# Transformer block: window attention, pooling, convolution and top-two mixture of experts

A Trainium2 kernel in raw Bass, and a series of changes to it. Each change is traced through the code, then its result is given.

The kernel is written as one program per engine inside a block, with named semaphores for every hand-over between engines. Sync streams weights into three slots and later the expert weights, while Pool builds the relative bias through the DRAM scratch tensors `rpad` and `rwin` into `cuts[8]`, and adds it to the mask in `bm`. The Tensor engine fills PSUM banks in the order of `PLAN`, raising `psum_full`; the Scalar and Vector engines empty them and raise `evac_a` and `evac_d`. After attention, pooling and convolution are mixed back into `x`, the tokens are routed to 16 experts with capacities `CAP` and up to `MAXOV` overflow tiles, whose outputs go to `yd`. The last loop gathers two `yd` rows per token through `slot_u`, combines them and normalises the result for the output.

## The inputs

The reference program's inputs, by name, type and shape:

~~~text
x_prompt: float32 [1, 128, 1024]
x_sample: float32 [1, 512, 1024]
cache_k: float32 [1, 1, 256, 8, 64]
cache_v: float32 [1, 1, 256, 8, 64]
c: float32 [1, 1024]
c_ctx: float32 [1024]
w_ada: float32 [1, 1024, 6144]
b_ada: float32 [1, 6144]
norm1_g: float32 [1, 1024]
norm2_g: float32 [1, 1024]
w_in: float32 [1, 1024, 2304]
w_out: float32 [1, 1024, 1024]
rpb: float32 [1, 8, 15, 31]
pool_w: float32 [1, 4, 64, 64]
pool_scale: float32 [1, 256]
conv_w: float32 [1, 31, 256]
conv_b: float32 [1, 256]
conv_ln_g: float32 [1, 256]
conv_ln_b: float32 [1, 256]
conv_pw_w: float32 [1, 256, 256]
conv_pw_b: float32 [1, 256]
w_router: float32 [1024, 16]
b_router: float32 [16]
moe_w_gate: float32 [1, 16, 1024, 512]
moe_w_up: float32 [1, 16, 1024, 512]
moe_w_down: float32 [1, 16, 512, 1024]
final_g: float32 [1024]
~~~

## The kernel

This version passes the check below. Parts that the changes do not touch are left out, as marked.

~~~python
from contextlib import ExitStack
import numpy as np
import concourse.bass as bass
from concourse import mybir
from concourse.alu_op_type import AluOpType as ALU
ACT = mybir.ActivationFunctionType
F32 = mybir.dt.float32
U32 = mybir.dt.uint32
I32 = mybir.dt.int32
AX = mybir.AxisListType
P = 128
D = 1024
KD = D // P
NCTX = 128
NLAT = 512
NTOK = NLAT + NCTX
TT = NTOK // P
ROWS, COLS = 8, 64
G, GC = 8, 8
H, DH = 8, 64
DA = H * DH
PAST = 256
WR, WC = 8, 16
NE, NG, EPG = 16, 4, 4
DFF = 512
FC = DFF // P
TAPS = 31
HALO = TAPS // 2
EPS = 1e-6
NEG = -1e30
PADP = 8
LP = NLAT + 2 * PADP + NCTX + 2 * PADP
LC = NLAT + 2 * HALO + NCTX + 2 * HALO
CTXP = NLAT + 2 * PADP
CTXC = NLAT + 2 * HALO
NACC = LC - 2 * HALO
CAP = [P] * 6 + [96] * 6 + [64] * 4
VISIT = [0, 1, 12, 2, 6, 7, 13, 3, 8, 9, 14, 4, 10, 11, 5, 15]
def most_overflow():
    left, n = 2 * NTOK, 0
    for least in [c + 1 for c in sorted(CAP)] + [P] * (2 * NTOK // P):
        if left < least:
            return n
        left, n = left - least, n + 1
MAXOV = most_overflow()
MAXOV += MAXOV % 2
NT = NE + MAXOV + 2
BIG = NE + MAXOV
RING = 6
CW = [("ident", P), ("tri", P), ("ones", P), ("iota", P), ("tok", TT), ("tie", 16),
# ... lines 51 to 55 left out
CWID = _o
VR = [("c_ctx", 8), ("c", 8), ("norm1_g", 8), ("b_ada", 48)]
# ... lines 58 to 62 left out
NVEC = _o
# ... lines 64 to 67 left out
NCW = _o
def shape_constants():
    c = np.zeros((P, CWID), np.float32)
    def put(name, v):
        c[:, CO[name][0]:CO[name][1]] = v
# ... lines 73 to 141 left out
LAG = 2
PAIRS = 4 * H
STEPS = PAIRS + 6
BESIDE = {1: ("pw", 0), 2: ("pw", 1), 3: ("pwc",), 4: ("ada", 9), 5: ("adT", 9), 7: ("ada", 10), 8: ("adT", 10),
          10: ("ada", 11), 11: ("adT", 11), 18: ("modT",), PAIRS: ("Sc", 0), PAIRS + 1: ("Sc", 1), PAIRS + 4: ("wo", 0, 0)}
PLAN = fill_plan()
NTH = {key: n for n, (key, _) in enumerate(PLAN)}
ASIDE = {("ada", 1): 6, ("adT", 1): 7, ("ada", 3): 6, ("adT", 3): 7}
BANK = {key: ASIDE.get(key, n % RING) for key, n in NTH.items()}
WHO = {key: who for key, who in PLAN}
TURN = {key: sum(1 for k, w in PLAN[:n + 1] if w == who) for n, (key, who) in enumerate(PLAN)}
LAST = {3: ("pac",), 4: ("gc",), 0: ("qc",), 1: ("kc",), 2: ("vc",)}
ORDER = [("ada", 0), ("ada", 2), ("in", 3), ("ada", 1), ("ada", 3), ("in", 4), ("ada", 4), ("ada", 5), ("in", 0),
         ("ada", 6), ("in", 1), ("in", 2), ("ada", 7), ("ada", 8), ("ada", 9), ("ada", 10), ("ada", 11), ("out", 0),
         ("out", 1)]
SLOT = [0, 1, 2, 0, 1, 0, 1, 2, 1, 0, 2, 1, 0, 2, 1, 0, 2, 1, 0]
LOADS = [(key, key if key[0] == "ada" else LAST[key[1]] if key[0] == "in" else ("wo", TT - 1, 1)) for key in ORDER]
LOADNO = {key: n for n, (key, _) in enumerate(LOADS)}
NLOAD = len(LOADS)
BEFORE = [max([p for p in range(n) if SLOT[p] == SLOT[n]], default=None) for n in range(NLOAD)]
EVEN = SLOT[-3:]
EVEN_BASE = [SLOT.count(s) for s in EVEN]
def build(nc, t):
    ctx = ExitStack()
    def sb(name, shape, dt=F32):
        return ctx.enter_context(nc.sbuf_tensor(name, shape, dt))
    def sem(name):
        return ctx.enter_context(nc.semaphore(name))
    bank = [ctx.enter_context(nc.psum_tensor(f"bank{i}", [P, 512], F32)) for i in range(8)]
# ... lines 171 to 193 left out
    def K(name):
        return cst[:, CO[name][0]:CO[name][1]]
    def V(name):
        return (vecT if name in dict(VR) else cwT)[:, VO[name][0]:VO[name][0] + VO[name][1]]
# ... lines 198 to 246 left out
    S = {n: sem(n) for n in """cst_in vec_in cw_in small_in poolw_in cachek_in cachev_in rpb_in rpad_out rwin_out raw_in bc_in bc2_in
# ... lines 248 to 252 left out
        first_ready x2_ready ssq3_ready ms3_ready sqrt3_ready rms3_ready xn3_ready out_ready last_ready out_done
        zeros_ready zeros_out moe_stored over_stored gi_seen xg_seen gi_ready dve_chain pool_chain act_chain""".split()}
    w_slot = [sem(f"w_slot{i}") for i in range(3)]
    w_odd = [sem(f"w_odd{i}") for i in range(3)]
# ... lines 257 to 261 left out
    def chained(eng, name):
        n = [0]
        def link(ins):
            n[0] += 1
            ins.then_inc(S[name], 1)
            eng.wait_ge(S[name], n[0])
        return link
    def filled(eng, *key):
        eng.wait_ge(S["psum_full"], NTH[key] + 1)
        return bank[BANK[key]]
    def emptied(eng, *key):
        eng.wait_ge(S["evac_a" if WHO[key] == "A" else "evac_d"], TURN[key])
    def group(ap):
        return ap.rearrange("p (r g c) -> p g r c", r=ROWS, g=G)
    def ungroup(ap):
        return ap.rearrange("p (g r c) -> p g r c", r=ROWS, g=G)
    def ge(eng, s, n):
        if not (isinstance(n, int) and n <= 0):
            eng.wait_ge(S[s] if isinstance(s, str) else s, n)
    def over_tiles(eng, body, over_body=None):
        for n in range(NE):
            body(n // 2, n % 2)
        eng.wait_ge(S["oi_ready"], 1)
        more = eng.value_load(oi[0:1, 0:1], min_val=0, max_val=MAXOV)
        for b in range(2):
            with eng.If(more > b):
                (over_body or body)(NE // 2, b)
        with eng.If(more > 2):
            with eng.Fori(NE // 2 + 1, NE // 2 + MAXOV // 2) as i:
                for b in range(2):
                    with eng.If(more > i * 2 + (b - NE)):
                        (over_body or body)(i, b)
                eng.nop()
    def turn(i, b):
        return 2 * i + b if isinstance(i, int) else NE
    def place(n):
        return VISIT[n] if n < NE else n
    def cap(n):
        return CAP[VISIT[n]] if n < NE else P
    def pieces(n):
        return {P: 1, 96: 6, 64: 2}[cap(n)]
    def stored(b, n):
        return 16 * sum(pieces(m) for m in range(b, min(n, NE), 2))
    def y_stored(i, b):
        if isinstance(i, int):
            return stored(b, 2 * i + b) + 16 * max(0, i - NE // 2)
        return i * 16 + (stored(b, NE) - 16 * (NE // 2))
    block = ctx.enter_context(nc.Block())
    @block.sync
    def _(sp):
        sp.dma_start(cst[:, :], t["consts"]).then_inc(S["cst_in"], 16)
        for n, (key, _) in enumerate(LOADS):
            for i in range(TT) if n == 0 else ():
                if i < 4:
                    for g in range(2):
                        sp.dma_start(x[64 * g:64 * g + 64, i, :],
                                     t["x_sample"][0].rearrange("(r g c) d -> g r c d", r=ROWS, g=G)[2 * i + g]).then_inc(x_in[i], 16)
                else:
                    sp.dma_start(x[:, 4, :], t["x_prompt"][0]).then_inc(x_in[4], 16)
# ... lines 321 to 329 left out
                sp.wait_ge(S["psum_full"], NTH[LOADS[BEFORE[n]][1]] + 1)
            kind, j = key
            if kind == "ada":
                src = t["w_ada"][0].rearrange("(k p) n -> p k n", p=P)[:, :, 512 * j:512 * j + 512]
            elif kind == "in":
                src = t["w_in"][0].rearrange("(k p) n -> p k n", p=P)[:, :, 512 * j:min(512 * j + 512, 2304)]
            else:
                src = t["w_out"][0].rearrange("(k p) n -> p k n", p=P)[:, 4 * j:4 * j + 4, :]
            if n == 9:
                sp.wait_ge(S["zeros_ready"], 1)
                for q in range(NE, BIG):
                    sp.dma_start(t["yd"][q * P:(q + 1) * P, :], cuts[11]).then_inc(S["zeros_out"], 16)
                for q in range(NE):
                    if CAP[q] < P:
                        sp.dma_start(t["yd"][q * P + CAP[q]:(q + 1) * P, :], cuts[11][0:P - CAP[q], :]).then_inc(S["zeros_out"], 16)
            k, w = src.shape[1], src.shape[2]
            sp.dma_start(slots[:, SLOT[n], 0:k * w].rearrange("p (k n) -> p k n", k=k), src).then_inc(w_slot[SLOT[n]], 16)
        def expert(q, e):
            if q < 2:
                return t["moe_w_gate" if q == 0 else "moe_w_up"][0, e].rearrange("(p k) n -> p (k n)", k=KD)
            return t["moe_w_down"][0, e].rearrange("(k p) n -> p k n", p=P)
        def load(b, q, e):
            s = w_odd[q] if b else w_slot[EVEN[q]]
            dst = wset[b][q] if q < 2 else wset[b][q].rearrange("p (k n) -> p k n", k=FC)
            sp.dma_start(dst, expert(q, e)).then_inc(s, 16)
        for q in range(3):
            sp.wait_ge(S["psum_full"], NTH[LOADS[NLOAD - 3 + q][1]] + 1)
# ... lines 357 to 361 left out
        def store(b, tile):
            sp.wait_ge(S["y_evac_a"], tile + 1)
            sp.wait_ge(S["y_evac_d"], tile + 1)
            if not isinstance(tile, int) or cap(tile) == P:
                row = place(tile) * P if isinstance(tile, int) else tile * P
                sp.dma_start(t["yd"][bass.ds(row, P), :], yo[:, b, :]).then_inc(y_out[b], 16)
                return
            row = place(tile) * P
            for h in range(2):
                sp.dma_start(t["yd"][row:row + 64, 512 * h:512 * h + 512],
                             yo[64 * h:64 * h + 64, b, 0:512]).then_inc(y_out[b], 16)
            if cap(tile) == 96:
                for q in range(4):
                    sp.dma_start(t["yd"][row + 64:row + 96, 256 * q:256 * q + 256],
                                 yo[32 * q:32 * q + 32, b, 512:768]).then_inc(y_out[b], 16)
        for tile in range(NE - 2):
            b = tile % 2
            if tile == 0:
                sp.wait_ge(S["oi_ready"], 1)
            at_n = 1 + MAXOV + place(tile + 2) - 2
            e = sp.value_load(oi[0:1, at_n:at_n + 1], min_val=0, max_val=NE - 1)
            sp.wait_ge(S["gu_full"], tile * 2 + 1)
# ... lines 384 to 388 left out
            store(b, tile)
        more = sp.value_load(oi[0:1, 0:1], min_val=0, max_val=MAXOV)
        def load_more(b, tile, n):
            at_n = slice(n + 1, n + 2) if isinstance(n, int) else bass.ds(n + 1, 1)
# ... lines 393 to 412 left out
        with sp.If(more > 2):
            with sp.Fori(1, MAXOV // 2) as i:
                over_pair(i)
                sp.nop()
# ... lines 417 to 419 left out
        for c in range(TT):
            if c < TT - 1:
                sp.wait_ge(S["out_ready"], c + 1)
            else:
                sp.wait_ge(S["last_ready"], 1)
            if c < 4:
                for g in range(2):
                    sp.dma_start(t["y_sample"][0].rearrange("(r g c) d -> g r c d", r=ROWS, g=G)[2 * c + g],
                                 fy[64 * g:64 * g + 64, c, 1, :]).then_inc(S["out_done"], 16)
            else:
                sp.dma_start(t["y_prompt"][0], fy[:, c, 1, :]).then_inc(S["out_done"], 16)
        sp.wait_ge(S["out_done"], 16 * 9)
    @block.scalar
    def _(act):
        link = chained(act, "act_chain")
        sc = nc.scalar
        def evac(out, in_, func=ACT.Copy, last=True, **kw):
            ins = sc.activation(out, in_, func, **kw)
            if last:
                ins.then_inc(S["evac_a"], 1)
# ... lines 440 to 450 left out
        def ada(j):
            if j:
                filled(act, "adT", {2: 0, 1: 2, 3: 1}.get(j, j - 1))
            b = filled(act, "ada", j)
            evac(adr[:, :], b[:, 0:P])
        def adT(j):
            b = filled(act, "adT", j)
            evac(mod[:, j // 2, :, 4 * (j % 2):4 * (j % 2) + 4],
                 b[:, 0:P].rearrange("p (q s) -> p s q", q=4)[:, 0:2, :])
# ... lines 460 to 465 left out
        act.wait_ge(S["ms_ready"], 1)
        sc.activation(ss[:, 1, :], ss[:, 0, :], ACT.Sqrt).then_inc(S["sqrt_ready"], 1)
        for i in range(TT):
            b = filled(act, "xT", i, 0)
# ... lines 470 to 490 left out
        for m in range(4):
            b = filled(act, "q", m)
            evac(qT[:, m, 0:NLAT], b[:, :], scale=DH ** -0.5)
        b = filled(act, "qc")
        evac(qT[:, :, NLAT:NTOK], b[:, :].rearrange("p (m n) -> p m n", m=4), scale=DH ** -0.5)
        adT(5)
# ... lines 497 to 511 left out
        def swish():
            act.wait_ge(S["yn_ready"], 1)
            for m in range(2):
                for dst, src in ((sg[:, m, 0:NLAT], acc[:, m, 0:NLAT]),
                                 (sg[:, m, NLAT:NTOK], acc[:, m, CTXC:CTXC + NCTX])):
                    ins = sc.activation(dst, src, ACT.Silu, scale=V("conv_ln_g")[:, m:m + 1], bias=V("conv_ln_b")[:, m:m + 1])
            ins.then_inc(S["act_ready"], 1)
# ... lines 519 to 542 left out
        def pw(m):
            b = filled(act, "pw", m)
            evac(ungroup(mT[:, 6 + m, 0:NLAT]), group(b[:, :]), ACT.Identity, bias=V("conv_pw_b")[:, m:m + 1])
        def pwc():
            b = filled(act, "pwc")
            for m in range(2):
                evac(mT[:, 6 + m, NLAT:NTOK], b[:, m * P:(m + 1) * P], ACT.Identity, last=m == 1,
                     bias=V("conv_pw_b")[:, m:m + 1])
        def modT():
            b = filled(act, "modT")
            evac(mrow, b[0:64, 0:P])
        beside = {"pw": pw, "pwc": pwc, "ada": ada, "adT": adT, "modT": modT}
        def aT(i):
            b = filled(act, "aT", i)
            evac(mT[:, 0:4, i * P:(i + 1) * P], b[:, :].rearrange("p (m n) -> p m n", m=4))
        act.wait_ge(S["zeros_out"], 16 * (MAXOV + sum(c < P for c in CAP)))
        for i in range(STEPS):
            for u in (i, i + 1) if i < PAIRS and i % 2 == 0 else ():
                act.wait_ge(S["smax_done"], u + 1)
                b = filled(act, "S", u)
                nmx = st[:, 2, u:u + 1]
                sc.activation(pr[:, u % 4, 0:256], pr[:, u % 4, 0:256], ACT.Exp, bias=nmx)
                evac(pr[:, u % 4, 256:512], b[:, 256:512], ACT.Exp, bias=nmx)
            if i in BESIDE and BESIDE[i][0] in beside:
                beside[BESIDE[i][0]](*BESIDE[i][1:])
            if 2 <= i < PAIRS + 2:
                s = i - 2
                if s >= 2:
# ... lines 571 to 583 left out
        def rms2(i):
            emptied(act, "wo", i, 1)
            if i >= 1:
                act.wait_ge(S["ssq2_ready"], i)
            sc.activation(junk2, x[:, i, :], ACT.Square, accum_out=ss[:, 0, i:i + 1]).then_inc(S["ssq2_ready"], 1)
            act.wait_ge(S["ms2_ready"], i + 1)
            sc.activation(ss[:, 1, i:i + 1], ss[:, 0, i:i + 1], ACT.Sqrt).then_inc(S["sqrt2_ready"], 1)
        def h2_out_of_psum(i):
            for hf in range(2):
                b = filled(act, "hT", i, hf)
                evac(h2T[:, 4 * hf:4 * hf + 4, i * P:(i + 1) * P], b[:, :].rearrange("p (k n) -> p k n", k=4))
        rms2(0)
        aT(4)
        for i in range(1, TT + LAG):
# ... lines 598 to 601 left out
            if i >= LAG:
# ... lines 603 to 607 left out
                evac(rw[:, c * NE:(c + 1) * NE], b[:, 0:NE], ACT.Copy if c < TT - LAG else ACT.Sigmoid)
        def xt_out(i, b):
            c = cap(turn(i, b))
            act.wait_ge(S["xt_full"], i * 4 + (2 * b + 1))
            ge(act, "gu_full", i * 4 + (2 * b - 2))
            sc.activation(xt[:, b, 0:4, 0:c], bank[0][:, :].rearrange("p (k n) -> p k n", k=4)[:, :, 0:c],
                          ACT.Copy).then_inc(S["xt_evac_a"], 1)
        def tiles(i, b):
# ... lines 616 to 619 left out
            sc.activation(gs[:, b, 0:w], bank[2][:, 0:w], ACT.Silu).then_inc(S["silu_done"], 1)
            xt_out(i + b, 1 - b)
            act.wait_ge(S["hidT_full"], i * 4 + (2 * b + 1))
            ge(act, "y_full", i * 4 + (2 * b - 2))
# ... lines 624 to 628 left out
            sc.activation(yo[:, b, 0:w], bank[4][:, 0:w], ACT.Copy).then_inc(S["y_evac_a"], 1)
        xt_out(0, 0)
        over_tiles(act, tiles)
        def gate(c):
            act.wait_ge(fy_in[c], 32)
            sc.activation(fy[:, c, 0, :], fy[:, c, 0, :], ACT.Copy, scale=wts[:, 0, c:c + 1]).then_inc(S["first_ready"], 1)
        gate(0)
        gate(1)
        for d in range(TT):
            act.wait_ge(S["x2_ready"], d + 1)
            sc.activation(fy[:, d, 1, :], x[:, d, :], ACT.Square, accum_out=ss[:, 0, d:d + 1]).then_inc(S["ssq3_ready"], 1)
            if d + 2 < TT:
                gate(d + 2)
            act.wait_ge(S["ms3_ready"], d + 1)
            sc.activation(ss[:, 1, d:d + 1], ss[:, 0, d:d + 1], ACT.Sqrt).then_inc(S["sqrt3_ready"], 1)
            if d < TT - 1:
                act.wait_ge(S["rms3_ready"], d + 1)
                sc.activation(fy[:, d, 1, :], x[:, d, :], ACT.Copy, scale=ss[:, 2, d:d + 1]).then_inc(S["xn3_ready"], 1)
    @block.vector
    def _(dve):
        link = chained(dve, "dve_chain")
        v = nc.vector
        def evac(out, in_):
            v.tensor_copy(out, in_).then_inc(S["evac_d"], 1)
        b = filled(dve, "vec")
        evac(vecT[:, :], b[:, 0:NVEC])
        dve.wait_ge(S["ssq_ready"], 1)
        v.tensor_scalar(ss[:, 0, :], ss[:, 0, :], 1.0 / D, EPS, ALU.mult, ALU.add).then_inc(S["ms_ready"], 1)
        dve.wait_ge(S["sqrt_ready"], 1)
        link(v.reciprocal(ss[:, 2, :], ss[:, 1, :]))
        for i in range(TT):
            if i >= 2:
                filled(dve, "xT", i - 2, 1)
            v.tensor_scalar(xn[:, i % 2, :], x[:, i, :], ss[:, 2, i:i + 1], None, ALU.mult).then_inc(S["xn_ready"], 1)
            if i >= 1:
                b = filled(dve, "xT", i - 1, 1)
# ... lines 665 to 728 left out
        def add_mixed(i, hf):
            if (i, hf) == (0, 0):
                dve.wait_ge(S["bc_in"], 16 * 4)
            b = filled(dve, "wo", i, hf)
            cols = slice(512 * hf, 512 * hf + 512)
            link(v.tensor_tensor(b[:, :], b[:, :], bc[:, 0 if i < 4 else 1, cols], ALU.mult))
            v.tensor_tensor(x[:, i, cols], x[:, i, cols], b[:, :], ALU.add).then_inc(S["evac_d"], 1)
# ... lines 736 to 750 left out
        for i in range(TT):
# ... lines 752 to 757 left out
            dve.wait_ge(S["ssq2_ready"], i + 1)
            v.tensor_scalar(ss[:, 0, i:i + 1], ss[:, 0, i:i + 1], 1.0 / D, EPS, ALU.mult, ALU.add).then_inc(S["ms2_ready"], 1)
            dve.wait_ge(S["sqrt2_ready"], i + 1)
            link(v.reciprocal(ss[:, 2, i:i + 1], ss[:, 1, i:i + 1]))
            if i == 0:
                filled(dve, "aT", 4)
            if i == 4:
                dve.wait_ge(S["bc2_in"], 16 * 2)
            if i >= 2:
                dve.wait_ge(h2_out[i % 2], 16 * (i // 2))
                filled(dve, "hT", i - 2, 1)
            ins = v.scalar_tensor_tensor(h2[:, i % 2, :], x[:, i, :], ss[:, 2, i:i + 1],
                                         bc[:, 2, :] if i < 4 else bc2[:, 0, :], ALU.mult, ALU.mult)
            if i < TT - 1:
                ins.then_inc(S["hn_ready"], 1)
# ... lines 773 to 778 left out
        W = ra[:, 4736:5120]
# ... lines 780 to 783 left out
        def three(ap):
            return ap.rearrange("p (i e) -> p i e", i=TT)
# ... lines 786 to 825 left out
        def pick(dst, vals):
            w = two.rearrange("p (k i e) -> p k i e", k=2, i=TT)
            link(v.tensor_tensor(w, hot.rearrange("p k (i e) -> p k i e", i=TT),
                                 vals.unsqueeze(1).to_broadcast([P, 2, TT, NE]), ALU.mult))
            link(v.tensor_reduce(dst, w, AX.X, ALU.add))
        q10 = pb_[:, 0:160].rearrange("p (q k i) -> p q k i", q=16, k=2)
        ex, rk, ofs, jt, row, til, ov, tt_, sl = (q10[:, q] for q in range(9))
        room = re[:, 4096:5120]
        no_later = room[:, 592:848].rearrange("p (e f) -> p e f", f=NE)
        link(v.tensor_tensor(no_later, K("iota")[:, 0:NE].unsqueeze(1).to_broadcast([P, NE, NE]),
                             K("iota")[:, 0:NE].unsqueeze(2).to_broadcast([P, NE, NE]), ALU.is_le))
        b = filled(dve, "rank")
        rank, rows = cnt, misc[:, 0:NE]
        v.tensor_copy(rows, b[:, 2 * n:2 * n + NE])
        link(v.tensor_copy(rank, b[:, 0:n]))
        v.tensor_tensor(rank, rank, b[:, n:2 * n], ALU.add).then_inc(S["evac_d"], 1)
        emptied(dve, "rank")
        tab = room[:, 0:48].rearrange("p (t e) -> p t e", t=3)
        base, capy, off = tab[:, 0], tab[:, 1], tab[:, 2]
        key, excess, nov, upto, small = (room[:, o:o + NE] for o in (48, 64, 80, 96, 112))
        pairs = room[:, 128:128 + 196].rearrange("p (a b) -> p a b", a=14)
        order, late = base[:, 2:NE], small[:, 2:NE]
        link(v.memset(small, 0.0))
        link(v.tensor_copy(base[:, 0:2], K("iota")[:, 0:2]))
        link(v.scalar_tensor_tensor(key, rows, float(NE), K("iota")[:, 0:NE], ALU.mult, ALU.subtract))
        link(v.tensor_tensor(pairs, key[:, 2:NE].unsqueeze(1).to_broadcast([P, 14, 14]),
                             key[:, 2:NE].unsqueeze(2).to_broadcast([P, 14, 14]), ALU.is_gt))
        link(v.tensor_reduce(order, pairs, AX.X, ALU.add))
        link(v.tensor_scalar(late, order, 4.0, -32.0, ALU.is_ge, ALU.mult))
        link(v.tensor_scalar(capy[:, 2:NE], order, 10.0, -32.0, ALU.is_ge, ALU.mult))
# ... lines 856 to 859 left out
        link(v.tensor_tensor(excess, rows, capy, ALU.subtract))
        over5 = room[:, 128:208].rearrange("p (e q) -> p e q", q=5)
        link(v.tensor_tensor(over5, excess.unsqueeze(2).to_broadcast([P, NE, 5]),
                             K("thr")[:, 0:5].unsqueeze(1).to_broadcast([P, NE, 5]), ALU.is_gt))
        link(v.tensor_reduce(nov, over5, AX.X, ALU.add))
        sums = room[:, 336:592].rearrange("p (e f) -> p e f", f=NE)
        link(v.tensor_tensor(sums, nov.unsqueeze(1).to_broadcast([P, NE, NE]),
                             no_later, ALU.mult))
        link(v.tensor_reduce(upto, sums, AX.X, ALU.add))
        link(v.tensor_tensor(off, upto, nov, ALU.subtract))
        pick(rk, three(rank))
        hits = room[:, 336:816].rearrange("p (t a e) -> p t a e", t=3, e=NE)
        link(v.tensor_tensor(hits, hot.rearrange("p k (i e) -> p (k i) e", e=NE).unsqueeze(1).to_broadcast([P, 3, 2 * TT, NE]),
                             tab.unsqueeze(2).to_broadcast([P, 3, 2 * TT, NE]), ALU.mult))
        of3 = room[:, 816:846].rearrange("p (t a) -> p t a", t=3)
        link(v.tensor_reduce(of3, hits, AX.X, ALU.add))
        bs, cp, ofs = (of3[:, q].rearrange("p (k i) -> p k i", k=2) for q in range(3))
        link(v.tensor_tensor(ov, rk, cp, ALU.subtract))
        over4 = room[:, 928:968].rearrange("p (a q) -> p a q", q=4)
        link(v.tensor_tensor(over4, ov.rearrange("p k i -> p (k i)").unsqueeze(2).to_broadcast([P, 2 * TT, 4]),
                             K("thr")[:, 1:5].unsqueeze(1).to_broadcast([P, 2 * TT, 4]), ALU.is_ge))
# ... lines 881 to 900 left out
        evac(ridx[:, :], b[:, 0:NT])
        names = room[:, 968:968 + 1 + MAXOV + 14]
        link(v.tensor_copy(names[:, 0:1], upto[:, 15:16]))
        tv = pa_[:, 64:64 + MAXOV * NE].rearrange("p (j e) -> p j e", j=MAXOV)
        jj = K("iota")[:, 0:MAXOV].unsqueeze(2).to_broadcast([P, MAXOV, NE])
        def row16(ap):
            return ap.unsqueeze(1).to_broadcast([P, MAXOV, NE])
        tu = W[:, 0:MAXOV * NE].rearrange("p (j e) -> p j e", j=MAXOV)
        link(v.tensor_tensor(tv, jj, row16(off), ALU.is_ge))
        link(v.tensor_tensor(tu, jj, row16(upto), ALU.is_lt))
        link(v.tensor_tensor(tv, tv, tu, ALU.mult))
        link(v.tensor_tensor(tv, tv, row16(K("iota")[:, 0:NE]), ALU.mult))
        link(v.tensor_reduce(names[:, 1:1 + MAXOV], tv, AX.X, ALU.add))
        link(v.tensor_tensor(pairs, K("iota")[:, 2:NE].unsqueeze(2).to_broadcast([P, 14, 14]),
                             base[:, 2:NE].unsqueeze(1).to_broadcast([P, 14, 14]), ALU.is_equal))
        link(v.tensor_tensor(pairs, pairs, K("iota")[:, 2:NE].unsqueeze(1).to_broadcast([P, 14, 14]), ALU.mult))
        link(v.tensor_reduce(names[:, 1 + MAXOV:], pairs, AX.X, ALU.add))
        v.tensor_copy(oi[:, 0:1 + MAXOV + 14], names).then_inc(S["oi_ready"], 1)
        pf = ra[:, 4096:4160].rearrange("p (b n) -> p b n", b=2)
        for k in range(2):
# ... lines 921 to 924 left out
        for k in range(2):
            link(v.tensor_tensor(wts[:, k, :], wts[:, k, :], pf[:, 1, 8:8 + TT], ALU.mult))
        def xt_out(i, b):
            c = cap(turn(i, b))
            dve.wait_ge(S["xt_full"], i * 4 + (2 * b + 2))
            ge(dve, "gu_full", i * 4 + (2 * b - 2))
            v.tensor_copy(xt[:, b, 4:8, 0:c],
                          bank[1][:, :].rearrange("p (k n) -> p k n", k=4)[:, :, 0:c]).then_inc(S["xt_evac_d"], 1)
        def tiles(i, b):
# ... lines 934 to 937 left out
            for cols in {P: (slice(0, 256), slice(256, 512)), 96: (slice(0, 256), slice(256, 384)),
                         64: (slice(0, 128), slice(128, 256))}[c]:
                v.tensor_tensor(hid[:, b, cols], gs[:, b, cols], bank[3][:, cols], ALU.mult).then_inc(S["hid_done"], 1)
            dve.wait_ge(S["hidT_full"], i * 4 + (2 * b + 2))
            ge(dve, "y_full", i * 4 + (2 * b - 2))
            a, w = {P: (256, 256), 96: (256, 128), 64: (128, 128)}[c]
            v.tensor_copy(hidT[:, b, a:a + w], bank[7][:, 0:w]).then_inc(S["hidT_evac_d"], 1)
            xt_out(i + b, 1 - b)
            dve.wait_ge(S["y_full"], i * 4 + (2 * b + 2))
            ge(dve, y_out[b], y_stored(i, b))
            a, w = (256, 256) if c == 64 else (512, 256 if c == 96 else 512)
            v.tensor_copy(yo[:, b, a:a + w], bank[5][:, 0:w]).then_inc(S["y_evac_d"], 1)
        xt_out(0, 0)
        over_tiles(dve, tiles)
        def mean_square(c):
            dve.wait_ge(S["ssq3_ready"], c + 1)
            v.tensor_scalar(ss[:, 0, c:c + 1], ss[:, 0, c:c + 1], 1.0 / D, EPS, ALU.mult, ALU.add).then_inc(S["ms3_ready"], 1)
        def inverse(c):
            dve.wait_ge(S["sqrt3_ready"], c + 1)
            v.reciprocal(ss[:, 2, c:c + 1], ss[:, 1, c:c + 1]).then_inc(S["rms3_ready"], 1)
        dve.wait_ge(S["bcend_in"], 16 * 3)
        for c in range(TT):
            dve.wait_ge(S["first_ready"], c + 1)
            link(v.scalar_tensor_tensor(fy[:, c, 0, :], fy[:, c, 1, :], wts[:, 1, c:c + 1], fy[:, c, 0, :],
                                        ALU.mult, ALU.add))
            if c >= 1:
                mean_square(c - 1)
            link(v.tensor_tensor(fy[:, c, 0, :], fy[:, c, 0, :], bc[:, 0 if c < 4 else 1, :], ALU.mult))
            if c >= 1:
                inverse(c - 1)
            v.tensor_tensor(x[:, c, :], x[:, c, :], fy[:, c, 0, :], ALU.add).then_inc(S["x2_ready"], 1)
        mean_square(TT - 1)
        inverse(TT - 1)
        dve.wait_ge(S["rms3_ready"], TT)
        v.scalar_tensor_tensor(fy[:, TT - 1, 1, :], x[:, TT - 1, :], ss[:, 2, TT - 1:TT], bc[:, 2, :],
                               ALU.mult, ALU.mult).then_inc(S["last_ready"], 1)
    @block.gpsimd
    def _(pool):
        link = chained(pool, "pool_chain")
        g = nc.gpsimd
        g.memset(cond[:, :, :], 0.0).then_inc(S["cond_zero"], 1)
        link(g.memset(rprow[0:120, :], 0.0))
        pool.dma_start(rprow[0:120, 0:31], t["rpb"][0].rearrange("h a b -> (h a) b")).then_inc(S["rpb_in"], 16)
        pool.dma_start(cwrow[0:2 * TAPS, :], t["conv_w"][0].rearrange("k (m p) -> (k m) p", p=P)).then_inc(S["cw_in"], 16)
        for name, rows in VR2:
            src = t[name]
            if len(src.shape) == 2:
                src = src[0]
            o = VO[name][0]
            pool.dma_start(cwrow[o:o + rows, :], src.rearrange("(a p) -> a p", p=P)).then_inc(S["cw_in"], 16)
        g.memset(poolw[:, :, :], 0.0).then_inc(S["rpad_ready"], 1)
        g.memset(vl[:, :, :, DH:DH + 1], 1.0)
        g.memset(vc[:, :, :, DH:DH + 1], 1.0)
        g.memset(vp[:, :, DH:DH + 1], 1.0).then_inc(S["ones_ready"], 1)
        g.memset(rc[:, 0:2 * LP], 0.0).then_inc(S["pads_ready"], 1)
        g.memset(cuts[11], 0.0).then_inc(S["zeros_ready"], 1)
        pool.wait_ge(S["rpad_ready"], 1)
        for q in range(4):
            a, m = 64 * (q % 2), q // 2
            pool.dma_start(poolw[a:a + 64, m, a:a + 64], t["pool_w"][0, q]).then_inc(S["poolw_in"], 16)
        pool.wait_ge(S["rpb_in"], 16)
        pool.dma_start(t["rpad"], rprow[0:120, :]).then_inc(S["rpad_out"], 16)
        filled(pool, "xT", TT - 1, 1)
        g.memset(re[:, 0:e0], 0.0).then_inc(S["pads_ready"], 1)
        def modulation(vec, a=0, n=KD):
            emptied(pool, "adT", 2 * vec + (a + n) // 4 - 1)
            m = mod[:, vec, :, a:a + n]
            def both(rows):
                return rows.unsqueeze(1).to_broadcast([P, 2, n])
            ins = g.tensor_tensor(m, m, both(V("b_ada")[:, 8 * vec + a:8 * vec + a + n]), ALU.add)
            if vec in (1, 4):
                link(ins)
                link(g.tensor_scalar(m, m, 1.0, None, ALU.add))
                ins = g.tensor_tensor(m, m, both(V("norm1_g" if vec == 1 else "norm2_g")[:, a:a + n]), ALU.mult)
            ins.then_inc(S["mod_ready"], 1)
        pool.wait_ge(S["evac_d"], 1)
        for a in (0, 4):
            modulation(0, a, 4)
            modulation(1, a, 4)
        pool.wait_ge(S["h_ready"], KD)
        g.tensor_copy(hT0[:, :, 0:64], hT[:, :, NLAT - 64:NLAT])
        g.tensor_copy(hT0[:, :, 64:128], hT[:, :, 0:64]).then_inc(S["h0_ready"], 1)
        pool.wait_ge(S["rpad_out"], 16)
        rp = t["rpad"].rearrange("(h a) w -> h a w", h=H)
        flat = t["rwin"].rearrange("q h a w -> (q h a w)")
        pool.wait_ge(S["zeros_ready"], 1)
        pool.dma_start(flat[0:8].unsqueeze(0), cuts[11][0:1, 0:8]).then_inc(S["rwin_out"], 16)
        pool.dma_start(flat[8 + 16384:24576].rearrange("(a b) -> a b", a=8), cuts[11][0:8, 0:1023]).then_inc(S["rwin_out"], 16)
        for qr in range(ROWS):
            pool.dma_start(flat[8 + 2048 * qr:8 + 2048 * qr + 2048].rearrange("(h a w) -> h a w", h=H, a=8),
                           rp[:, 7 - qr:15 - qr, 0:32]).then_inc(S["rwin_out"], 16)
        pool.wait_ge(S["rwin_out"], 16 * (ROWS + 2))
        for gq in range(2):
            for qc in range(GC):
                a = 15 - 8 * gq - qc
                pool.dma_start(cuts[8][64 * gq + qc:64 * gq + 64:8, :],
                               flat[a:a + 16384].rearrange("(q n) -> q n", q=ROWS)).then_inc(S["raw_in"], 16)
        emptied(pool, "pac")
        seg = ((PADP, 0, NLAT), (CTXP + PADP, NLAT, NCTX))
        def mean(src, m, half):
            p = slice(64 * half, 64 * half + 64)
            for a, b, w in seg:
                link(g.tensor_scalar(df[p, m, b:b + w], src[p, m, a:a + w], K("invw")[p, m:m + 1], None, ALU.mult))
        pool.wait_ge(S["cst_in"], 16)
        link(g.tensor_tensor(s1[:, :, 1:LP], up[:, :, 0:LP - 1], up[:, :, 1:LP], ALU.add))
        mean(s1, 0, 0)
        link(g.tensor_tensor(s2[:, :, 2:LP - 1], s1[:, :, 1:LP - 2], s1[:, :, 3:LP], ALU.add))
        mean(s2, 0, 1)
        link(g.tensor_tensor(s1[:, :, 4:LP - 3], s2[:, :, 2:LP - 5], s2[:, :, 6:LP - 1], ALU.add))
# ... lines 1047 to 1058 left out
        pool.dma_start(t["new_v"][0, 0], vp[:, :, 0:DH]).then_inc(S["vcache_out"], 16)
        emptied(pool, "ko")
        pool.dma_start(t["new_k"][0, 0].rearrange("n h e -> n (h e)"), at).then_inc(S["kcache_out"], 16)
        def row(vec, who):
            r = (2 * vec + who) * KD
            return t["modr"][r:r + KD, :].rearrange("a b -> (a b)").unsqueeze(0).to_broadcast([P, D])
        pool.wait_ge(S["raw_in"], 16 * 16)
        for s in range(PAIRS):
            if s >= 4:
                pool.wait_ge(S["smax_done"], s - 3)
            tile, h = s // H, s % H
            var = (0, 1, 1, 2)[tile]
            g.tensor_tensor(bm[:, s % 4, :].rearrange("p (g r c) -> p g r c", g=4, r=8),
                            raw[:, h, :, :].rearrange("p r (g c) -> p g r c", g=4),
                            K("mask")[:, 256 * var:256 * var + 256].rearrange("p (g r c) -> p g r c", g=4, r=8),
                            ALU.add).then_inc(S["bm_ready"], 1)
            if s == 11:
                modulation(4)
            if s == 16:
                modulation(5)
            if s == 22:
                emptied(pool, "modT")
                pool.dma_start(t["modr"], mrow).then_inc(S["mrow_out"], 16)
            if s == 25:
                pool.wait_ge(S["mrow_out"], 16)
                for q, (vec, who) in enumerate(((0, 1), (0, 0), (2, 1), (1, 1))):
                    pool.dma_start(bc[:, q, :], row(vec, who)).then_inc(S["bc_in"], 16)
        emptied(pool, "aT", 4)
        for q, vec in enumerate((2, 1)):
            pool.dma_start(bc2[:, q, :], row(vec, 0)).then_inc(S["bc2_in"], 16)
        for i in range(TT):
            if i < TT - 1:
                pool.wait_ge(S["hn_ready"], i + 1)
                g.tensor_tensor(h2[:, i % 2, :], h2[:, i % 2, :], bc[:, 3, :], ALU.add).then_inc(S["h2_ready"], 1)
                pool.wait_ge(S["h2_ready"], i + 1)
            else:
                pool.wait_ge(S["h2_last"], 1)
            pool.dma_start(t["h2d"][i * P:(i + 1) * P, :], h2[:, i % 2, :]).then_inc(h2_out[i % 2], 16)
        for q, src in enumerate((row(3, 1), row(3, 0), t["final_g"].rearrange("(a n) -> a n", a=1).to_broadcast([P, D]))):
            pool.dma_start(bc[:, q, :], src).then_inc(S["bcend_in"], 16)
        pool.wait_ge(h2_out[0], 16 * 3)
        pool.wait_ge(h2_out[1], 16 * 2)
# ... lines 1101 to 1112 left out
        def tiles(i, b):
            pool.wait_ge(S["xt_full"], i * 4 + (2 * b + 2))
            gather(b, i * 2 + (2 + b))
        def overflow(i, b):
            tiles(i, b)
            pool.wait_ge(xg_in[b], i * 16 + 32)
            pool.sem_inc(S["xg_seen"], 1)
# ... lines 1120 to 1123 left out
        for c in range(TT):
            for k in range(2):
                g.indirect_dma_start(fy[:, c, k, :], None, t["yd"],
                                     bass.IndirectOffsetOnAxis(ap=slot_u[:, k, c:c + 1], axis=0)).then_inc(fy_in[c], 16)
        pool.wait_ge(S["bcend_in"], 48)
        for c in range(TT - 1):
            pool.wait_ge(S["xn3_ready"], c + 1)
            g.tensor_tensor(fy[:, c, 1, :], fy[:, c, 1, :], bc[:, 2, :], ALU.mult).then_inc(S["out_ready"], 1)
        pool.wait_ge(S["vcache_out"], 16)
    @block.tensor
# ... lines 1134 to 1143 left out
        def give(ins):
            ins.then_inc(S["psum_full"], 1)
        def slot(*key):
            n = LOADNO[key]
            pe.wait_ge(w_slot[SLOT[n]], 16 * SLOT[:n + 1].count(SLOT[n]))
            return slots[:, SLOT[n], :]
        def transposes(key, tiles):
            b = take(*key)
            for q, ap in enumerate(tiles):
                ins = nc.tensor.transpose(b[:, q * P:(q + 1) * P], ap, ident)
            give(ins)
# ... lines 1155 to 1168 left out
        def keep_warm(n):
            for _ in range(n):
                mm(bank[7][:, 0:P], ident, ident, start=True, stop=True)
        def adT(j):
            emptied(pe, "ada", j)
            b = take("adT", j)
            give(nc.tensor.transpose(b[:, 0:P], adr[:, :], ident))
# ... lines 1176 to 1205 left out
        def begin(k, ms):
            pe.wait_ge(S["h_ready"], k + 1)
            for m in ms:
                mm(bank[BANK["pa", m]][:, :], w3[:, k, m * P:(m + 1) * P], hT[:, k, 0:NLAT], start=k == 0, stop=False)
# ... lines 1210 to 1232 left out
        def channel_sums(key, pieces):
            b = take(key)
            for m, ap in enumerate(pieces):
                ins = mm(b[:, 0:ap.shape[1]], K("ones"), ap, start=m == 0, stop=m == 1)
            give(ins)
# ... lines 1238 to 1266 left out
        def pw(m):
            pe.wait_ge(S["act_ready"], 1)
            b = take("pw", m)
            for k in range(2):
                ins = mm(b[:, :], pww[:, k, m * P:(m + 1) * P], sg[:, k, 0:NLAT], start=k == 0, stop=k == 1)
            give(ins)
        def pwc():
            b = take("pwc")
            for m in range(2):
                for k in range(2):
                    ins = mm(b[:, m * P:(m + 1) * P], pww[:, k, m * P:(m + 1) * P], sg[:, k, NLAT:NTOK],
                             start=k == 0, stop=k == 1)
            give(ins)
        def modT():
            pe.wait_ge(S["mod_ready"], 8)
            b = take("modT")
            give(nc.tensor.transpose(b[0:64, 0:P], mod[:, 2:6, :, :].rearrange("p v s k -> p (v s k)"), ident))
        def prompt_scores(j):
            b = take("Sc", j)
            for q in range(4):
                p = slice(64 * j, 64 * j + 64)
                ins = mm(b[:, q * P:(q + 1) * P], qT[p, q, NLAT:NTOK], kpT[p, q, :], start=True, stop=True)
            give(ins)
# ... lines 1290 to 1301 left out
        def aT(i):
            pe.wait_ge(S["o_free"], 2 * i + 2)
            transposes(("aT", i), [at[:, m * P:(m + 1) * P] for m in range(4)])
        def o_bank(u):
            if u >= 2:
                pe.wait_ge(S["o_free"], u - 1)
            return bank[6 + u % 2]
# ... lines 1309 to 1397 left out
        def weights(i, b, q):
            if b:
                pe.wait_ge(w_odd[q], i * 16 + 16)
            else:
                pe.wait_ge(w_slot[EVEN[q]], i * 16 + 16 * (EVEN_BASE[q] + 1))
            return wset[b][q].rearrange("p (k n) -> p k n", k=KD if q < 2 else FC)
        def gate_up_rows(q, w, rows):
            for k in range(KD):
                ins = mm(bank[2 + q][:, :], rows[:, k, :], w[:, k, :], start=k == 0, stop=k == KD - 1)
            return ins
        def gate_up_halves(q, w, rows):
            for k in range(KD):
                for h in range(2):
                    ins = mm(bank[2 + q][64 * h:64 * h + 64, 0:256], rows[:, k, 0:64], w[:, k, 256 * h:256 * h + 256],
                             start=k == 0, stop=k == KD - 1)
            return ins
        def gate_up_quarters(q, w, rows):
            for k in range(KD):
                for h in range(4):
                    ins = mm(bank[2 + q][32 * h:32 * h + 32, 256:384], rows[:, k, 64:96], w[:, k, P * h:P * h + P],
                             start=k == 0, stop=k == KD - 1)
            return ins
        def down_rows(hf, wd, ht, lead):
            for f in range(FC):
                if lead and f == 2:
                    lead()
                ins = mm(bank[4 + hf][:, :], ht[:, f * P:(f + 1) * P], wd[:, f, 512 * hf:512 * hf + 512],
                         start=f == 0, stop=f == FC - 1)
            return ins
# ... lines 1427 to 1433 left out
        def down_quarters(to, wd, ht):
            for f in range(FC):
                for h in range(4):
                    ins = mm(to[32 * h:32 * h + 32, 0:256], ht[:, 256 + 32 * f:288 + 32 * f], wd[:, f, 256 * h:256 * h + 256],
                             start=f == 0, stop=f == FC - 1)
            return ins
# ... lines 1440 to 1490 left out
_INS = ["x_prompt", "x_sample", "cache_k", "cache_v", "c", "c_ctx", "w_ada", "b_ada", "norm1_g", "norm2_g", "w_in",
        "w_out", "rpb", "pool_w", "pool_scale", "conv_w", "conv_b", "conv_ln_g", "conv_ln_b", "conv_pw_w",
        "conv_pw_b", "w_router", "b_router", "moe_w_gate", "moe_w_up", "moe_w_down", "final_g"]
_OUTS = [("y_prompt", (1, NCTX, D)), ("y_sample", (1, NLAT, D)), ("new_k", (1, 1, NCTX, H, DH)),
         ("new_v", (1, 1, NCTX, H, DH))]
_SCRATCH = [("h2d", (NTOK, D)), ("yd", (BIG * P, D)), ("modr", (64, P)), ("rpad", (120, 48)), ("rwin", (8, H, 8, 48))]
def kernel(**inputs):
# ... lines 1498 to 1502 left out
    for name in _INS + ["consts"]:
        a = shape_constants() if name == "consts" else _np.ascontiguousarray(inputs[name])
        arrays[f"in_{name}"] = a
        t[name] = nc.dram_tensor(f"in_{name}", a.shape, F32, kind="ExternalInput").ap()
    for name, shape in _OUTS:
        t[name] = nc.dram_tensor(f"out_{name}", shape, F32, kind="ExternalOutput").ap()
    for name, shape in _SCRATCH:
        t[name] = nc.dram_tensor(f"scratch_{name}", shape, F32, kind="Internal").ap()
# ... lines 1511 to 1514 left out
~~~

## The check

Each version is built for the chip and then run in the instruction-level simulator with its race detector on. The run must end, and the outputs must be finite and agree with the reference within bounds. A version can fail by a data race (a PSUM bank conflict among them), a semaphore race, a deadlock, NaN or inf, wrong values, a read of memory that it has not written, or a refusal by the build. The simulator fills memory that was never written with NaN and refuses most reads of bytes that still belong to an earlier tile.

## Change 1, to the kernel above

~~~diff
--- before.py
+++ after.py
@@ -977,7 +977,7 @@
         g = nc.gpsimd
         g.memset(cond[:, :, :], 0.0).then_inc(S["cond_zero"], 1)
         link(g.memset(rprow[0:120, :], 0.0))
-        pool.dma_start(rprow[0:120, 0:31], t["rpb"][0].rearrange("h a b -> (h a) b")).then_inc(S["rpb_in"], 16)
+        pool.dma_start(rprow[0:120, 8:8 + 31], t["rpb"][0].rearrange("h a b -> (h a) b")).then_inc(S["rpb_in"], 16)
         pool.dma_start(cwrow[0:2 * TAPS, :], t["conv_w"][0].rearrange("k (m p) -> (k m) p", p=P)).then_inc(S["cw_in"], 16)
         for name, rows in VR2:
             src = t[name]
@@ -1019,19 +1019,14 @@
         g.tensor_copy(hT0[:, :, 64:128], hT[:, :, 0:64]).then_inc(S["h0_ready"], 1)
         pool.wait_ge(S["rpad_out"], 16)
         rp = t["rpad"].rearrange("(h a) w -> h a w", h=H)
-        flat = t["rwin"].rearrange("q h a w -> (q h a w)")
-        pool.wait_ge(S["zeros_ready"], 1)
-        pool.dma_start(flat[0:8].unsqueeze(0), cuts[11][0:1, 0:8]).then_inc(S["rwin_out"], 16)
-        pool.dma_start(flat[8 + 16384:24576].rearrange("(a b) -> a b", a=8), cuts[11][0:8, 0:1023]).then_inc(S["rwin_out"], 16)
         for qr in range(ROWS):
-            pool.dma_start(flat[8 + 2048 * qr:8 + 2048 * qr + 2048].rearrange("(h a w) -> h a w", h=H, a=8),
-                           rp[:, 7 - qr:15 - qr, 0:32]).then_inc(S["rwin_out"], 16)
-        pool.wait_ge(S["rwin_out"], 16 * (ROWS + 2))
+            pool.dma_start(t["rwin"][qr], rp[:, 7 - qr:15 - qr, :]).then_inc(S["rwin_out"], 16)
+        pool.wait_ge(S["rwin_out"], 16 * ROWS)
         for gq in range(2):
             for qc in range(GC):
                 a = 15 - 8 * gq - qc
-                pool.dma_start(cuts[8][64 * gq + qc:64 * gq + 64:8, :],
-                               flat[a:a + 16384].rearrange("(q n) -> q n", q=ROWS)).then_inc(S["raw_in"], 16)
+                pool.dma_start(cuts[8][64 * gq + qc:64 * gq + 64:8, :].rearrange("p (n w) -> p n w", w=32),
+                               t["rwin"].rearrange("q h a w -> q (h a) w")[:, :, a:a + 32]).then_inc(S["raw_in"], 16)
         emptied(pool, "pac")
         seg = ((PADP, 0, NLAT), (CTXP + PADP, NLAT, NCTX))
         def mean(src, m, half):
~~~

The bias table `rpb` now lands at column 8 of `rprow`, `rwin` keeps whole 48-column rows, and each load of `cuts[8]` takes a 32-column window at column `a`; the flat view and its zero fills go. Two things are to be checked: whether each window holds the bias entries its queries and keys need, and whether `rwin_out` reaches its new count only once all of `rwin` is written.

`rprow` is cleared over its 48 columns, and `rprow[0:120, 8:8 + 31]` puts bias column j at column 8 + j. `rwin[qr]` takes rows 7 - qr to 14 - qr of each head at full width. `a = 15 - 8 * gq - qc` runs from 15 to 0, so `a:a + 32` ends at column 46, and key column c receives bias column a + c - 8. The flat layout gave the same index: row n began at 8 + 32n and was read from a + 32n. Indices outside 0 to 30 have no table entry and now read written zeros. Both sides of each load are [8, 64, 32].

`rpb_in` and then `rpad_out` are awaited before the copies. Eight copies of 8 * 8 * 48 elements cover all 24576, each adding 16. The Trainium skill's DMA page says only the full increment means landed data; `16 * ROWS` is 128, which needs all eight. No transfer here reads `cuts[11]` any more, so the dropped `zeros_ready` wait guarded nothing that remains on this queue.

Verdict: it passes the check.

Result: the version passed the check.

## Change 2, to the kernel above

~~~diff
--- before.py
+++ after.py
@@ -1022,7 +1022,7 @@
         flat = t["rwin"].rearrange("q h a w -> (q h a w)")
         pool.wait_ge(S["zeros_ready"], 1)
         pool.dma_start(flat[0:8].unsqueeze(0), cuts[11][0:1, 0:8]).then_inc(S["rwin_out"], 16)
-        pool.dma_start(flat[8 + 16384:24576].rearrange("(a b) -> a b", a=8), cuts[11][0:8, 0:1023]).then_inc(S["rwin_out"], 16)
+        pool.dma_start(flat[16400:24576].rearrange("(a b) -> a b", a=8), cuts[11][0:8, 0:1022]).then_inc(S["rwin_out"], 16)
         for qr in range(ROWS):
             pool.dma_start(flat[8 + 2048 * qr:8 + 2048 * qr + 2048].rearrange("(h a w) -> h a w", h=H, a=8),
                            rp[:, 7 - qr:15 - qr, 0:32]).then_inc(S["rwin_out"], 16)
~~~

The zero fill behind the bias rows in `rwin` now starts at element 16400 of `flat` instead of 16392, in eight pieces of 1022 elements. Two things are to be checked: whether every element of `flat` that the loads `flat[a:a + 16384]` read has been written, and whether the two sides of the shortened fill match in shape and stay inside `flat` and `cuts[11]`.

`flat` has 8 * 8 * 8 * 48 = 24576 elements. The first fill writes elements 0 to 7. The eight `qr` copies write 2048 elements each starting at 8, so together 8 to 16391. The other fill now begins at 16400, and no printed line writes 16392 to 16399. The loads read `flat[a:a + 16384]` with `a = 15 - 8 * gq - qc`. The first pass, `gq` 0 and `qc` 0, has a = 15 and reads up to element 16398. It therefore covers 16392 to 16398, seven unwritten elements at the end of its eighth 2048-element piece, bound for partition 56 of `cuts[8]`.

The fill itself is well formed: 24576 - 16400 = 8176 = 8 * 1022, equal to the source `cuts[11][0:8, 0:1022]`, and it ends exactly at the end of `flat`. `rwin_out` still collects ten transfers, 160, which is `16 * (ROWS + 2)`. The wait passes, and the first window load takes the simulator's NaN from the scratch tensor `rwin`.

Verdict: it produces NaN or inf.

Result: the version produced NaN or inf.

~~~text
NonfiniteError: scratch_rwin has 7 nan elements, 0.042724609375%
~~~

## Change 3, on top of change 1

~~~diff
--- before.py
+++ after.py
@@ -339,9 +339,6 @@
                 sp.wait_ge(S["zeros_ready"], 1)
                 for q in range(NE, BIG):
                     sp.dma_start(t["yd"][q * P:(q + 1) * P, :], cuts[11]).then_inc(S["zeros_out"], 16)
-                for q in range(NE):
-                    if CAP[q] < P:
-                        sp.dma_start(t["yd"][q * P + CAP[q]:(q + 1) * P, :], cuts[11][0:P - CAP[q], :]).then_inc(S["zeros_out"], 16)
             k, w = src.shape[1], src.shape[2]
             sp.dma_start(slots[:, SLOT[n], 0:k * w].rearrange("p (k n) -> p k n", k=k), src).then_inc(w_slot[SLOT[n]], 16)
         def expert(q, e):
@@ -555,7 +552,7 @@
         def aT(i):
             b = filled(act, "aT", i)
             evac(mT[:, 0:4, i * P:(i + 1) * P], b[:, :].rearrange("p (m n) -> p m n", m=4))
-        act.wait_ge(S["zeros_out"], 16 * (MAXOV + sum(c < P for c in CAP)))
+        act.wait_ge(S["zeros_out"], 16 * MAXOV)
         for i in range(STEPS):
             for u in (i, i + 1) if i < PAIRS and i % 2 == 0 else ():
                 act.wait_ge(S["smax_done"], u + 1)
@@ -840,6 +837,7 @@
         link(v.tensor_copy(rank, b[:, 0:n]))
         v.tensor_tensor(rank, rank, b[:, n:2 * n], ALU.add).then_inc(S["evac_d"], 1)
         emptied(dve, "rank")
+        room = re[:, 4096:5120]
         tab = room[:, 0:48].rearrange("p (t e) -> p t e", t=3)
         base, capy, off = tab[:, 0], tab[:, 1], tab[:, 2]
         key, excess, nov, upto, small = (room[:, o:o + NE] for o in (48, 64, 80, 96, 112))
~~~

The zero fills of the `yd` rows past `CAP[q]` are removed, the Scalar engine's wait on `zeros_out` is lowered, and `room` is defined a second time. Two things are to be checked: whether every `yd` row that the final gathers reach through `slot_u` is written by a store or a remaining fill, and whether `16 * MAXOV` counts every remaining transfer that reads `cuts[11]`.

Each final gather takes from `yd` only the rows that `slot_u` names. `store` writes all 128 rows of a tile whose capacity is `P`. For 96 it writes rows 0 to 63 in two column halves and rows 64 to 95 in four quarters; for 64 it writes the halves alone. Rows past `CAP[q]` were thus written only by the removed fills and held zeros. A slot naming one would have replaced an expert's output by zeros, yet the version it starts from agrees with the reference within bounds, so likely no slot does. Tokens beyond `capy` are counted by `nov` into overflow tiles, and the rows of `range(NE, BIG)` are still filled.

`most_overflow()` gives 13, rounded up to `MAXOV` = 14. The remaining fills are 14 transfers of 16, or 224, exactly `16 * MAXOV`; the ten entries of `CAP` below `P` left both sides together. The version it starts from has no `rwin` fills reading `cuts[11]`. The second `room` names the same slice and issues no instruction.

Verdict: it passes the check.

Result: the version passed the check.

## Change 4, on top of change 1

~~~diff
--- before.py
+++ after.py
@@ -947,7 +947,6 @@
             ge(dve, y_out[b], y_stored(i, b))
             a, w = (256, 256) if c == 64 else (512, 256 if c == 96 else 512)
             v.tensor_copy(yo[:, b, a:a + w], bank[5][:, 0:w]).then_inc(S["y_evac_d"], 1)
-        xt_out(0, 0)
         over_tiles(dve, tiles)
         def mean_square(c):
             dve.wait_ge(S["ssq3_ready"], c + 1)
@@ -955,6 +954,10 @@
         def inverse(c):
             dve.wait_ge(S["sqrt3_ready"], c + 1)
             v.reciprocal(ss[:, 2, c:c + 1], ss[:, 1, c:c + 1]).then_inc(S["rms3_ready"], 1)
+        def finished(c):
+            dve.wait_ge(S["rms3_ready"], c + 1)
+            v.scalar_tensor_tensor(fy[:, c, 1, :], x[:, c, :], ss[:, 2, c:c + 1], bc[:, 2, :],
+                                   ALU.mult, ALU.mult).then_inc(S["out_ready"], 1)
         dve.wait_ge(S["bcend_in"], 16 * 3)
         for c in range(TT):
             dve.wait_ge(S["first_ready"], c + 1)
@@ -966,18 +969,18 @@
             if c >= 1:
                 inverse(c - 1)
             v.tensor_tensor(x[:, c, :], x[:, c, :], fy[:, c, 0, :], ALU.add).then_inc(S["x2_ready"], 1)
+            if c >= 1:
+                finished(c - 1)
         mean_square(TT - 1)
         inverse(TT - 1)
-        dve.wait_ge(S["rms3_ready"], TT)
-        v.scalar_tensor_tensor(fy[:, TT - 1, 1, :], x[:, TT - 1, :], ss[:, 2, TT - 1:TT], bc[:, 2, :],
-                               ALU.mult, ALU.mult).then_inc(S["last_ready"], 1)
+        finished(TT - 1)
     @block.gpsimd
     def _(pool):
         link = chained(pool, "pool_chain")
         g = nc.gpsimd
         g.memset(cond[:, :, :], 0.0).then_inc(S["cond_zero"], 1)
         link(g.memset(rprow[0:120, :], 0.0))
-        pool.dma_start(rprow[0:120, 8:8 + 31], t["rpb"][0].rearrange("h a b -> (h a) b")).then_inc(S["rpb_in"], 16)
+        pool.dma_start(rprow[0:120, 0:31], t["rpb"][0].rearrange("h a b -> (h a) b")).then_inc(S["rpb_in"], 16)
         pool.dma_start(cwrow[0:2 * TAPS, :], t["conv_w"][0].rearrange("k (m p) -> (k m) p", p=P)).then_inc(S["cw_in"], 16)
         for name, rows in VR2:
             src = t[name]
~~~

The Vector engine loses its opening `xt_out(0, 0)`, gains `finished(c)` for every output tile, and the `rpb` load returns to column 0 of `rprow`. Two things are to be checked: whether `xt[:, 0, 4:8]` and `xt_evac_d` are still supplied for the first tile, and whether `out_ready` and `last_ready` reach the sync queue's counts only when each `fy[:, c, 1, :]` is final.

The Vector engine's `xt_out` copies chunks 4 to 7 of `xt` out of `bank[1]` and holds the only printed increment of `xt_evac_d`. Without the opening call, its first call is `xt_out(i + b, 1 - b)` inside `tiles(0, 0)`, which serves buffer 1 and stands behind the wait for `hidT_full` at 2. The first tile's products read `rows[:, k, :]` for all eight k, while the Scalar engine's `xt_out(0, 0)` supplies only chunks 0 to 3.

So `xt_evac_d` stays 0 and the Tensor engine cannot begin gate and up. `gu_full` stays 0, holding Sync at 1. The Scalar engine has no `bank[2]` for its Silu, so `silu_done` stays 0 and `gs` is missing. The Vector engine cannot form `hid`, `hidT_full` never reaches 2, and its `xt_out` is never reached: the circle is closed.

`last_ready` is no longer incremented, and Pool and Vector both write `fy[:, c, 1, :]` and raise `out_ready`. Those lines follow `over_tiles`, so they come later. The bias shifted by eight columns stops no queue.

Verdict: it deadlocks.

Result: the version deadlocked.

~~~text
DeadlockException: Deadlock detected!
simulate(): machine quiescent with 46 timeline(s) still parked — deadlock:
  core 0 I-1254: parked on SemWait { wait: SyncWait { sync_type: semaphore, id: 157, ant_name: Some("gu_full"), wait_mode: sem_ge_imm, wait_value: Some(1), wait_reg: None }, receive_overhead_ns: 8 }
  core 0 I-1256: parked on DeviceAcquire { device: Engine { engine: Activation, component: WAIT_STAGE }, role: OTHER, parts: DeviceParts { mask: 65535, mode: 0 } }
  core 0 I-1258: parked on DeviceAcquire { device: Engine { engine: Activation, component: WAIT_STAGE }, role: OTHER, parts: DeviceParts { mask: 65535, mode: 0 } }
  core 0 I-1260: parked on DeviceAcquire { device: Engine { engine: Activation, component: WAIT_STAGE }, role: OTHER, parts: DeviceParts { mask: 65535, mode: 0 } }
[cut]
~~~
